# A change to a kernel

A Trainium2 kernel in raw Bass. Each change is traced through the code before it is run; then its result is given, and at the end why.

## The inputs

From the reference program:

~~~python
D_MODEL = 1024
BATCH = 1
SEQ = 256
DEPTH = 2
GRID_W = 64
CTX_LEN = 256
N_MIXERS = 4
EPS = 1e-6
ROPE_THETA = 10000.0
Q_BLOCK = 128
FNET_GROUPS = 8
FNET_GROUP_DIM = D_MODEL // FNET_GROUPS
DIFF_HEAD_DIM = 64
DIFF_HEADS = D_MODEL // (2 * DIFF_HEAD_DIM)
HGRN_EXPAND = 128
HGRN_HEADS = D_MODEL // HGRN_EXPAND
HGRN_HEAD_V = D_MODEL // HGRN_HEADS
HGRN_FORGET_DIM = HGRN_HEADS * HGRN_EXPAND
HGRN_CHUNK = 64
GQA_HEAD_DIM = 128
GQA_Q_HEADS = D_MODEL // GQA_HEAD_DIM
GQA_KV_HEADS = 2
GQA_GROUP = GQA_Q_HEADS // GQA_KV_HEADS
D_FF = -(-8 * D_MODEL // (3 * 256)) * 256
N_FNET_LAYERS = len(range(0, DEPTH, N_MIXERS))
N_DIFF_LAYERS = len(range(1, DEPTH, N_MIXERS))
N_HGRN_LAYERS = len(range(2, DEPTH, N_MIXERS))
N_GQA_LAYERS = len(range(3, DEPTH, N_MIXERS))
DEPTH_2 = 1
D_MIX = D_MODEL
D_LRU = D_MIX // 2
LRU_HEADS = 8
LRU_HEAD_DIM = D_LRU // LRU_HEADS
CONV_WIDTH = 4
LRU_C = 8.0
D_GLA = D_MIX - D_LRU
GLA_HEADS = 4
GLA_DV = D_GLA // GLA_HEADS
TOP_K = 2
def setup_inputs(seed=0):
    out = dict(first_inputs(seed))
    for name, value in second_inputs(seed + 1).items():
        if name != "x":
            out[name + "_2"] = value
    return out
def setup_inputs(seed=0):
    import zlib
    import numpy as np
    out = dict(_drawn_inputs(seed))
    spreads = {}
    factors = {'diff_q_gain': 3.458,
     'diff_k_gain': 4.78,
     'lru_br_2': 18.485,
     'lru_bi_2': 3.961,
     'gla_ba_2': 8.0,
     'b_coarse_2': 8.0,
     'b_fine_2': 8.0,
     'diff_subln_gain': 2.671}
    for name, (base, spread) in spreads.items():
        noise = np.random.default_rng([zlib.crc32(name.encode()), seed]).standard_normal(out[name].shape)
        drawn = base * np.exp(spread * noise) if base else spread * noise
        out[name] = __import__('jax').numpy.asarray(drawn.astype(out[name].dtype))
    for name, factor in factors.items():
        out[name] = (out[name] * factor).astype(out[name].dtype)
    return out
~~~

## The kernel

This version passes the check below. Parts that the changes do not touch are left out, as marked.

~~~python
import math
from contextlib import ExitStack
import numpy as np
import concourse.bass as bass
from concourse import mybir
F32 = mybir.dt.float32
F32R = mybir.dt.float32r
I32 = mybir.dt.int32
U32 = mybir.dt.uint32
ALU = mybir.AluOpType
ACT = mybir.ActivationFunctionType
AX = mybir.AxisListType.X
P = 128
D = 1024
KC = 8
L = 256
L2 = 512
DFF = 2816
FC = DFF // P
# ... lines 20 to 25 stand in the diff
RING2 = 18
SMALL_SLOT, TMP_SLOT = 17, 16
# ... lines 28 to 53 left out
NSM = 0
# ... lines 55 to 58 left out
DIN = (0, 4, 1, 5, 2, 6, 3, 7, 8, 9, 10, 11)
WIN = (0, 1, 4, 5, 6, 7, 2, 3, 8, 9)
SPLIT = [("fnet", b) for b in range(4)]
for _l in range(2):
    SPLIT += [("fin", _l, b) for b in range(22)] + [("fout", _l, half, kb) for half in range(2) for kb in range(6)]
    if _l == 0:
# ... lines 65 to 77 stand in the diff
for _m, _t in enumerate(SPLIT):
    STREAM.append(_t)
    if 1 <= _m - _first <= 24:
# ... lines 81 to 92 stand in the diff
        MOE += [(name, 2 * _p + i, kh) for name in ("eg", "eu") for kh in range(2) for i in range(2)]
    if _p >= 1:
        MOE += [("ed", 2 * _p - 2 + i, half) for half in range(2) for i in range(2)]
EARLY = {("win", WIN[5]): 0, ("win", WIN[6]): 1}
STREAM = [x for t in STREAM for x in [t] + ([MOE[EARLY[t]]] if t in EARLY else [])] + MOE[len(EARLY):]
# ... lines 98 to 105 stand in the diff
    what, b, _ = UNITS[u]
    return ("din", b if what == "q" else 4 + b)
class Signal:
    def __init__(self, sem, events):
        self.sem, self.value, self.count, self.total = sem, {}, 0, len(events)
# ... lines 111 to 113 left out
    def at(self, *name):
        return self.sem, self.value[name]
    def up(self, *name):
        self.count += 1
        assert self.value[name] == self.count, name
        return self.sem, 1
# ... lines 120 to 123 left out
        self.sem, self.count = sem, 0
    def up(self):
        self.count += 1
        return self.sem, 1
    def now(self):
        return self.sem, self.count
def program(nc, wblk, cols_d, cons_d, small_d, wa2_d, xin_d, xnat_d, dft_d, rope_d, out_d):
    ctx = ExitStack()
    with ctx:
# ... lines 133 to 136 left out
        def signal(name, events):
            return Signal(sem(name), events)
# ... lines 139 to 144 left out
        rst = sb("rst", [P, 2, L2])
# ... lines 146 to 148 left out
        pick = sb("pick", [P, 2, 32])
        tiny = sb("tiny", [P, 256])
# ... lines 151 to 153 left out
        def own(name, shape, dt=F32):
            g = nc.sbuf_tensor(name, shape, dt)
            stage.append(g)
            return g.__enter__()
# ... lines 158 to 171 left out
        FN = (L2, L)
        FH, FHID, FHSP, FSIL = [], [], [], []
        NSP = (2, 4)
        stage_sum = []
        def ffn_memory(layer):
            n = FN[layer]
            FH.append((own(f"Hh{layer}", [P, KC, n], F32R), own(f"Hl{layer}", [P, KC, n], F32R)))
            FHID.append(own(f"hid{layer}", [P, FC, L2]))
            FHSP.append(own(f"hsp{layer}", [P, NSP[layer], 2, n], F32R))
# ... lines 181 to 186 stand in the diff
        A4 = own("heads4", [P, 4, 2, L], F32R)
# ... lines 188 to 212 left out
        bank = [twin[i // 2][:, (i % 2) * 512:(i % 2 + 1) * 512] for i in range(8)]
# ... lines 214 to 221 left out
        cact = part(small, NSM, 2, KC, 32)
# ... lines 223 to 242 left out
        eps = lcol[:, 60:61]
        ident, ones = con("ident"), con("ones")
        LAT, CX = (0, L), (L, L2)
        NORM_N = (L2, L2, L2, L, L, L, L)
        NORM_SQ = (None, chunks(FHID[0]), part(att, 0, KC, L2), part(att, 2048, KC, L), narrow(FHID[1]), sq5, xg[:, 0, :, :])
        NORM_STREAMS = ((LAT, CX), (LAT, CX), (LAT, CX), (LAT,), (LAT,), (LAT,), (LAT,))
# ... lines 249 to 256 left out
        NORM_DST = (None, FH[0], AH, FH[1], XH, hM, hM)
        SUM_BANK = (None, 5, 3, 5, 3, 5, 4)
# ... lines 259 to 267 left out
        FILL = [14, 15, SMALL_SLOT, 7, 8, 9, 10, 11, 12, 13, 6, TMP_SLOT] + [(NPRE + i) % RING for i in range(RING)] + [4, 5]
        slots, landings, uses, earlier = {}, {}, {}, {}
        for n, tag in enumerate(STREAM):
            slot = FILL[MOE.index(tag) % RING2] if tag in MOE else sum(t not in MOE for t in STREAM[:n]) % RING
            slots[n], earlier[n], uses[slot] = slot, uses.get(slot, (None, 0))[0], (tag, uses.get(slot, (None, 0))[1] + 1)
            landings[n] = uses[slot][1]
        def landed(tag):
            n = PLACE[tag]
            return s_ring[slots[n]], 16 * landings[n]
        def block_of(tag):
            slot = slots[PLACE[tag]]
            if slot == SMALL_SLOT:
# ... lines 280 to 287 stand in the diff
            return block_of(SPLIT[m])[:, r], whi[:, m % 2, r], wlo[:, m % 2, r]
        events = []
        for m, t in enumerate(SPLIT):
            if t[0] in ("fnet", "fin"):
                mine = [[t + (0,)], [t + (1,)]]
            elif t[0] == "fout":
                kn = 4 if t[3] < 5 else 2
                mine = [[t[:3] + (4 * t[3] + kk,)] for kk in range(kn)]
                if t[1:] == (1, 1, 5):
                    mine = [[]]
                if t[3] == 5:
                    mine[-1:] = [[("fend",) + t[1:3] + (q,)] for q in range(4)]
            elif t[0] == "din" and t[1] < 4:
                mine = [[t + (0,)]]
            elif t[0] == "din":
                mine = [[t + (0,)], [t + (1,)]]
            elif t == ("wout", 3):
                mine = [[t + (0,)], [t]]
            else:
                mine = [[t]]
            mine[-1].append(("done", m))
            events += mine
        s_wmm = signal("weight_products", events)
        s_cond = signal("conditions_ready", [("c0",), ("c2",)])
# ... lines 312 to 322 stand in the diff
        def modulated(layer, s, chunk6):
# ... lines 324 to 329 left out
        s_root = signal("roots", [(r,) for r in range(1, 7)])
        triples = [(r, c, s) for r in (1, 2, 3, 4, 6) for c in range(KC) for s in range(len(NORM_STREAMS[r]))]
        s_ny = signal("normed", triples)
        s_nh = signal("normed_high", [t for t in triples if t[0] < 6])
        s_nl = signal("normed_low", [t for t in triples if 1 <= t[0] < 5])
# ... lines 335 to 435 left out
        d_sil = signal("d_gates", [(x, f) for x in range(NE) for f in range(4)])
# ... lines 437 to 442 stand in the diff
        zflat = Z.rearrange("p c s n -> p (c s n)")
# ... lines 444 to 537 left out
        def expert_block(tag):
            return block_of(tag).rearrange("p (k c) -> p k c", k=4)
# ... lines 540 to 553 stand in the diff
            def room(n):
                slot = slots[n]
                if slot == SMALL_SLOT:
                    e.wait_ge(*s_xp.at("wi", 1))
# ... lines 558 to 563 stand in the diff
                    e.wait_ge(*s_xv.end())
# ... lines 565 to 604 left out
        def pe(e):
            def warm(n, b):
                constants_only(e, n, b)
            def ada_rows(n, ks):
                layer, s = SETS[n]
                for k in ks:
                    tag = ("ada", layer, s, k)
                    w = block_of(tag)
                    e.wait_ge(*landed(tag))
                    if k == 0 and n:
                        e.wait_ge(*s_arow.at(n - 1))
                        if n == 1:
# ... lines 617 to 623 stand in the diff
                e.wait_ge(*s_arow.at(n - 1))
# ... lines 625 to 630 stand in the diff
                if n:
# ... lines 632 to 659 left out
            def turn_tokens(q):
                for t2 in range(2):
                    b = bank[TURN_BANK[t2, q]]
                    for k in range(4):
# ... lines 664 to 674 stand in the diff
            def mm3(out, w, x, start, stop, swap=False):
                for n, (i, j) in enumerate(((0, 0), (0, 1), (1, 0))):
# ... lines 677 to 720 left out
            for c in range(KC):
# ... lines 722 to 734 left out
                if c in MODS:
                    ada_rows(*MODS[c])
                if c == 1:
# ... lines 738 to 744 stand in the diff
                last = len(NORM_STREAMS[2 * layer + 1]) - 1
# ... lines 746 to 748 left out
                first = [parts(("fin", layer, 0), KC), None]
                for what, k in FIRST_PAIRS:
                    if first[what] is None:
# ... lines 752 to 757 stand in the diff
                        t = mm3(bank[2 * what + m][:, 0:n], [w[:, k, m * P:(m + 1) * P] for w in first[what]], [x[:, k, 0:n] for x in H],
                                k == 0, k == KC - 1)
                        if k == KC - 1:
                            t.then_inc(*s_wmm.up("fin", layer, what, m))
# ... lines 762 to 764 left out
                for bp in range(1, 11):
                    for what in range(2):
                        ws = parts(("fin", layer, 2 * bp + what), KC)
# ... lines 768 to 922 left out
            def first_units():
                ws = {}
                for u, k in FIRST_UNITS:
# ... lines 926 to 930 left out
                    if u == 0:
                        e.wait_ge(*s_nl.at(2, k, 1))
                    for m in range(2):
                        t4 = 2 * pr + m
                        for n, (i, j) in enumerate(((0, 0), (0, 1), (1, 0))):
                            t = e.matmul(bank[u][:, m * 256:(m + 1) * 256], AH[i][:, k, t4 * P:(t4 + 1) * P], ws[tag][j][:, k, :],
                                         start=k == 0 and m == 0 and n == 0, stop=k == KC - 1 and n == 2, skip_group_check=True)
# ... lines 938 to 950 stand in the diff
                if u == 10:
# ... lines 952 to 983 left out
                attention_out(c, range(4, KC))
# ... lines 985 to 995 stand in the diff
            def project(n, ms=range(2)):
                b = WIN[n]
                i = bank[n % 3]
                ws = parts(("win", b), KC)
                if n >= 3:
                    e.wait_ge(*s_xa.at("in", WIN[n - 3]))
# ... lines 1002 to 1079 left out
            def mixer_out(b, ks):
# ... lines 1081 to 1098 left out
                    if b == 3 and m == 0:
                        t.then_inc(*s_wmm.up("wout", 3, 0))
# ... lines 1101 to 1108 stand in the diff
                if k % 2 == 0:
                    low_quarter(("win", 0), k // 2)
                e.wait_ge(*s_nl.at(4, k, 0))
# ... lines 1112 to 1118 left out
            t.then_inc(*s_wmm.up("win", 0))
# ... lines 1120 to 1122 left out
                t = e.matmul(bank[3][:, m * L:(m + 1) * L], wa2[:, m * P:(m + 1) * P], glr[0:16, :], start=True, stop=True)
            t.then_inc(*s_xp.up("z"))
# ... lines 1125 to 1131 stand in the diff
            keys_turn()
# ... lines 1133 to 1332 left out
            def up(p):
                for i in range(2):
                    x = 2 * p + i
                    e.wait_ge(*d_selv.at(x))
                    e.wait_ge(*d_cta.at("comb"))
                    if p:
                        e.wait_ge(*d_hid.at(2 * p - 2, 3))
                    e.matmul(bank[4 + i][:, 0:L], selb[0:NE, :], combT[0:NE, :], start=True, stop=True).then_inc(*d_selp.up(x))
                all_tokens(p, "eg")
                all_tokens(p, "eu")
# ... lines 1343 to 1364 left out
        own_a = Chain(sem("act_own"))
        def act(e):
            at = [0]
            def split(upto):
                while at[0] < min(upto, 4 * len(SPLIT)):
                    m, h = divmod(at[0], 4)
                    at[0] += 1
                    w, hi, _ = quarter(m, h)
                    if h == 0:
                        e.wait_ge(*landed(SPLIT[m]))
                        if m >= 2:
                            e.wait_ge(*s_wmm.at("done", m - 2))
                    e.activation(hi, w, ACT.Copy).then_inc(*s_hi.up(m, h))
# ... lines 1378 to 1388 left out
                    square(r, c, ready)
# ... lines 1390 to 1396 stand in the diff
                for c in range(KC):
                    for s, (a, b) in enumerate(NORM_STREAMS[r]):
# ... lines 1399 to 1401 left out
                        e.activation(dst[:, c, a:b], NORM_SQ[r][:, c, a:b], ACT.Identity, bias=modcol(layer, s, chunk6, c)).then_inc(*s_nh.up(r, c, s))
# ... lines 1403 to 1405 left out
            e.wait_ge(*s_zero.at("cact"))
# ... lines 1407 to 1455 left out
            def ffn(layer, ready, after_norm, after_fin, after_block):
                n = FN[layer]
                nsp = NSP[layer]
                hid, hsp, sil = FHID[layer], FHSP[layer], FSIL[layer]
                def high_pair(half, k):
                    e.wait_ge(*s_hid.at(layer, k))
                    before = k - nsp if k >= nsp else FC - 1 - (FC - 1 - k) % nsp
                    if k >= nsp:
                        e.wait_ge(*s_wmm.at("fout", layer, half, before))
                    elif half and before < FC - 1:
                        e.wait_ge(*s_wmm.at("fout", layer, 0, before))
                    elif half:
                        e.wait_ge(*s_wmm.at("fend", layer, 0, 3))
# ... lines 1469 to 1476 stand in the diff
                    for what in range(2):
                        split(4 * (BLK["fin", layer, 2 * bp + what] + 2))
                        for m in range(2):
                            if what == 0:
                                e.wait_ge(*s_wmm.at("fin", layer, 2 * bp, m))
                                if bp:
                                    e.wait_ge(*s_hid.at(layer, 2 * bp - 2 + m))
                                e.activation(sil[:, m, 0:n], bank[(4 * bp + m) % 6][:, 0:n], ACT.Silu).then_inc(*s_sil.up(layer, bp, m))
                        if (bp, what) == (10, 0):
                            for k in range(nsp):
                                high_pair(0, k)
                        after_fin(2 * bp + what)
                for half in range(2):
                    pairs_done = 0 if half else nsp
                    for kb in range(6):
                        kn = 4 if kb < 5 else 2
                        m = BLK["fout", layer, half, kb]
                        for kk in range(kn):
                            while pairs_done < min(FC, 4 * kb + kk + nsp):
                                high_pair(half, pairs_done)
                                pairs_done += 1
                            split(4 * (m + 1) + (kk + 1) * (4 // kn))
                        after_block(6 * half + kb)
# ... lines 1500 to 1507 left out
            ffn(0, None, lambda: None,
# ... lines 1509 to 1517 stand in the diff
                dst = (qT if what == "q" else kT)[:, 2 * b:2 * b + 2, pr * L:(pr + 1) * L]
                e.wait_ge(*s_ut.at(u))
                e.activation(dst, unit_turned(u)[:, :].rearrange("p (h n) -> p h n", h=2), ACT.Copy).then_inc(*s_uk.up(u))
            for u in range(12):
# ... lines 1522 to 1525 left out
                e.wait_ge(*s_wmm.at(*unit_block(u), UNITS[u][2]))
# ... lines 1527 to 1599 left out
            def project(n):
# ... lines 1601 to 1618 left out
                else:
# ... lines 1620 to 1625 stand in the diff
            e.wait_ge(*s_xv.at("lam"))
            e.activation(se, se, ACT.Exp).then_inc(*own_a.up())
            e.wait_ge(*own_a.now())
            e.activation(o_, se, ACT.Ln, bias=1.0).then_inc(*s_xa.up("lam"))
# ... lines 1630 to 1736 left out
        def act_routed(e, last_squares):
            for p in range(NP + 1):
                q = p // 2
                if p < NP:
# ... lines 1741 to 1745 left out
                    if p >= 2:
# ... lines 1747 to 1753 stand in the diff
                        if p == NP and half:
# ... lines 1755 to 1758 left out
                        e.activation(osp[:, 0, half * 512:(half + 1) * 512], bank[6 + half][:, :], ACT.Copy,
                                     scale=gslot[:, (p - 1) % 2:(p - 1) % 2 + 1]).then_inc(*r_oh.up(p - 1, half))
# ... lines 1761 to 1782 left out
        def pool(e):
            e.memset(cact[:, :, :, :], 0.0).then_inc(*s_zero.up("cact"))
            e.memset(eps, EPS).then_inc(*s_zero.up("eps"))
            e.memset(pick[:, 0, 0:1], 1.0)
            e.memset(pick[:, 0, 1:32], 0.0)
# ... lines 1788 to 1807 stand in the diff
            e.wait_ge(*s_tab.at("scaled"))
            for i, name in enumerate(("qgain", "kgain")):
                for table, source, o in ((rotA, "cosr", 0), (rotB, "sinr", 128)):
                    gain = rop(name)[:, o:o + 128].rearrange("p (c d) -> p c d", c=2)
                    for m in range(2):
                        turn = rop(source)[:, 64 * m:64 * m + 64].rearrange("p (o d) -> p o d", o=1).to_broadcast([P, 2, 64])
                        for hh in range(2):
# ... lines 1815 to 1828 stand in the diff
                if pr == 0:
                    if u == 0:
                        e.wait_ge(*s_tab.at("made"))
                    e.tensor_tensor(z, y, rotA[:, 0 if what == "q" else 1, :], ALU.mult).then_inc(*s_ucos.up(u))
                    e.wait_ge(*s_ucos.at(u))
                    e.wait_ge(*s_usin.at(u))
                    e.tensor_tensor(z, z, usin[:, u % 2, :], ALU.add).then_inc(*s_uz.up(u))
# ... lines 1836 to 1868 stand in the diff
            def split(upto):
# ... lines 1870 to 1879 stand in the diff
                pv = turned_rows(n)[:, 0:32].rearrange("p (j g s) -> p s g j", j=4, g=4)
                for s in range(1 if layer == 2 else 2):
                    o = s * 48 + half * 16
                    e.tensor_tensor(mod[:, layer, o:o + 16].rearrange("p (g j) -> p g j", g=4), pv[:, s, :, :],
                                    col(f"ada{layer}", half * 16, 16).rearrange("p (g j) -> p g j", g=4), ALU.add).then_inc(*s_mod.up(n, s))
            def weigh(p, s):
# ... lines 1886 to 1888 left out
                if s == 0:
                    e.wait_ge(*landed(tag))
                    if k:
                        e.wait_ge(*s_adv.at(n, k - 1))
                    elif n > 3:
                        e.wait_ge(*s_adam.at("sum", n - 1))
                if k == 0:
                    t = e.tensor_scalar(ada_sums[s], w, c, None, ALU.mult)
                else:
# ... lines 1898 to 1903 stand in the diff
                t = e.tensor_tensor(NORM_SQ[r][:, c, 0:n], xT[:, c, 0:n], xT[:, c, 0:n], ALU.mult)
                t.then_inc(*(s_sqv.up(r, c) if c < KC - 1 else s_sql.up(r)))
            def merge(r, cs):
                n, sq = NORM_N[r], NORM_SQ[r]
                for c in cs:
# ... lines 1909 to 1911 left out
                    else:
                        e.wait_ge(*own_v.now())
# ... lines 1914 to 1917 left out
            def gains(r):
                layer, chunk6 = NORM_MOD[r]
                name, o = NORM_GAIN[r]
                for s in range(len(NORM_STREAMS[r])):
                    e.wait_ge(*modulated(layer, s, chunk6 + 1))
                    m = mod[:, layer, s * 48 + chunk6 * 8 + 8:s * 48 + chunk6 * 8 + 16]
                    t = e.scalar_tensor_tensor(NORM_A[r, s], m, 1.0, col(name, o, 8), ALU.add, ALU.mult)
                    if r:
# ... lines 1926 to 1936 stand in the diff
                    hi, lo = NORM_DST[r]
                    for s, (a, b) in enumerate(NORM_STREAMS[r]):
                        e.wait_ge(*s_nh.at(r, c, s))
                        e.scalar_tensor_tensor(lo[:, c, a:b], NORM_SQ[r][:, c, a:b], modcol(layer, s, chunk6, c), hi[:, c, a:b].bitcast(F32),
                                               ALU.add, ALU.subtract).then_inc(*s_nl.up(r, c, s))
                for c in range(KC):
# ... lines 1943 to 1950 stand in the diff
            e.wait_ge(s_dft, 16)
            e.wait_ge(*s_xroot.at(0))
            e.reciprocal(xrec, xsq).then_inc(*own_v.up())
            e.wait_ge(*own_v.now())
# ... lines 1955 to 2011 left out
            def ffn(layer, ready, after_fin, after_k, after_add):
# ... lines 2013 to 2016 left out
                def low_pair(half, k):
                    e.wait_ge(*s_hph.at(layer, half, k))
                    e.tensor_tensor(hsp[:, k % nsp, 1, 0:n], hid[:, k, 0:n], hsp[:, k % nsp, 0, 0:n].bitcast(F32),
# ... lines 2020 to 2026 stand in the diff
                        if (bp, what) == (10, 1):
                            for k in range(nsp):
                                low_pair(0, k)
                        for m in range(2):
                            if what == 1:
                                e.wait_ge(*s_wmm.at("fin", layer, 2 * bp + 1, m))
# ... lines 2033 to 2036 left out
                for half in range(2):
                    pairs_done = 2 if half else nsp
                    for kb in range(6):
# ... lines 2040 to 2047 left out
                        if kb == 5:
                            for q in range(4):
# ... lines 2050 to 2053 left out
                                for s in range(ns):
                                    r = slice(s * L, (s + 1) * L)
                                    e.scalar_tensor_tensor(xT[:, c, r], bank[c % 6][:, r], modcol(layer, s, 5, c), xT[:, c, r],
                                                           ALU.mult, ALU.add).then_inc(*s_fx.up(layer, c, s))
# ... lines 2058 to 2068 stand in the diff
                    square(2, 2 * j - 15, lambda c: e.wait_ge(*s_fx.at(0, c, 1)))
                if j == 10 and kk in (1, 2):
# ... lines 2071 to 2073 left out
            def added0(c):
                if c == 7:
# ... lines 2076 to 2082 stand in the diff
            e.tensor_tensor(tiny[:, 64:128], lr[:, 2, :], lr[:, 3, :], ALU.mult).then_inc(*own_v.up())
            e.wait_ge(*own_v.now())
            e.tensor_reduce(lcol[:, 0:2], tiny[:, 0:128].rearrange("p (a b) -> p a b", a=2), AX, ALU.add).then_inc(*s_lam.up("sum"))
            e.tensor_scalar(sgc, col("sg"), 1.0 - LAM_INIT, None, ALU.mult).then_inc(*s_lam.up("sg"))
            def norm_unit(u):
                what, b, pr = UNITS[u]
                ss, rs = usum[:, 8 * (u % 2):8 * (u % 2) + 8], urec[:, 8 * (u % 2):8 * (u % 2) + 8]
# ... lines 2090 to 2197 left out
            def early4(j, kk):
# ... lines 2199 to 2204 left out
            def added1(c):
                if c in (5, 6):
# ... lines 2207 to 2213 stand in the diff
                    split(4 * (BLK["win", b] + 2))
            def conv(i):
                e.wait_ge(*s_xa.at("in", i))
                e.wait_ge(*s_zero.at("lx"))
                for c in (2 * i, 2 * i + 1):
                    for k in range(3):
                        if k:
                            e.wait_ge(*own_v.now())
# ... lines 2222 to 2393 left out
            def own(t):
                t.then_inc(*own_v.up())
                e.wait_ge(*own_v.now())
# ... lines 2397 to 2446 left out
            def added_last(c):
                e.scalar_tensor_tensor(xT[:, c, 0:L], acc(c), modcol(2, 0, 5, c), xT[:, c, 0:L], ALU.mult, ALU.add).then_inc(*s_fin.up(c))
            with e.If(over == 0):
                dve_routed(e, added_last)
                normed(6)
# ... lines 2452 to 2458 stand in the diff
                    added_last(c)
                normed(6)
# ... lines 2461 to 2578 left out
    put("slot", np.tile(np.arange(64) + 1, (P, 1)))
# ... lines 2580 to 2681 left out
~~~

## The check

Each version is built for the chip and then run in the instruction-level simulator with its race detector on. The run must end, and the outputs must be finite and agree with the reference within bounds. A version can fail by a data race, a semaphore race, a deadlock, NaN or inf, wrong values, a read of memory that it has not written, or a refusal by the build. The simulator fills memory that was never written with NaN and refuses most reads of bytes that still belong to an earlier tile. The race detector takes semaphore waits and drains, with what follows from them, as order. Queue order serves between TensorE's matmuls and transposes, except in the row-tile case below; on another engine it does not order a compute instruction's write after an earlier compute instruction's read, whatever the distance. It also counts as data races, when nothing orders them, two engines on one PSUM bank and 32-partition quadrant, reads included; two matmuls from different row tiles of one tiling mode into one bank and quadrant; and two Pool instructions in which different Q7 cores both read or both write the same 16 partitions, the cores being counted from each operand's start partition. A wait on an engine's compute instruction covers its earlier compute instructions. Most reads of SBUF or PSUM bytes last written under another tensor's name are refused, padding included.

## Change 1, to the kernel above

~~~diff
--- before.py
+++ after.py
@@ -20,6 +20,7 @@
 NE = 32
 NP = NE // 2
 EPS = 1e-6
+LN_EXP = "natural_log_exp_and_others"
 LAM_INIT = 0.8 - 0.6 * math.exp(-0.3 * 1)
 BW = 2048
 RING = 4
@@ -65,13 +66,13 @@
         SPLIT += [("din", b) for b in DIN] + [("dout", b) for b in range(4)]
 SPLIT += [("win", b) for b in WIN] + [("wout", b) for b in range(4)]
 BLK = {t: m for m, t in enumerate(SPLIT)}
-POOL_ALL = [BLK["fin", 0, 1], BLK["din", DIN[1]], BLK["fin", 1, 1]]
-def pool_quarters(m):
-    return (0, 1, 2, 3) if m in POOL_ALL else ()
-def dve_quarters(m):
-    return () if m in POOL_ALL else (0, 1, 2, 3)
 def width(tag):
     return BW // 2 if tag[0] == "fout" and tag[3] == 5 else BW
+WEIGHED = {(0, 2 + i): (("fin", 0, 3 * i + 3), 3 * i + 2) for i in range(6)}
+WEIGHED.update({(1, 1 + i): (("fin", 0, 2 * i + 19), 2 * i + 18) for i in range(2)})
+WEIGHED.update({(1, 3 + i): (("fout", 0, j // 6, j % 6), (j, kk)) for i, (j, kk) in enumerate(((3, 1), (4, 1), (6, 1), (7, 1), (8, 1)))})
+WEIGHED.update({(2, 1 + i): (("fin", 1, 2 * i + 4), 2 * i + 4) for i in range(7)})
+PE_ROWS = {n: range(8) if n < 3 else range(2) if n == 6 else range(1) for n in (0, 1, 2, 6, 7, 8)}
 STREAM = [("ada", 0, 0, k) for k in range(6)]
 FRONT = {0: [(0, 6), (0, 7)] + [(1, k) for k in range(5)], 1: [(1, k) for k in range(5, 8)], 2: [(2, k) for k in range(5)], 3: [(2, k) for k in range(5, 8)]}
 _first = BLK["fin", 0, 0]
@@ -81,12 +82,10 @@
         STREAM.append(("ada", 1) + divmod(_m - _first - 1, 8))
     if _t[0] == "fnet":
         STREAM += [("ada", 0, s, k) for s, k in FRONT.get(_t[1], ())]
-    for _after, _s, _ks in ((("din", DIN[1]), 0, range(3)), (("din", DIN[2]), 0, (3,)), (("din", DIN[3]), 0, (4,)), (("din", DIN[4]), 0, (5,)),
-                            (("din", DIN[5]), 0, (6,)), (("din", DIN[6]), 0, (7,)), (("fin", 1, 1), 1, range(3)), (("fin", 1, 2), 1, (3,)), (("fin", 1, 3), 1, (4,)),
-                            (("fin", 1, 4), 1, (5,)), (("fin", 1, 5), 1, (6,)), (("fin", 1, 6), 1, (7,)), (("win", WIN[0]), 2, range(4)),
-                            (("win", WIN[1]), 2, (4,)), (("win", WIN[2]), 2, (5,)), (("win", WIN[3]), 2, (6,)), (("win", WIN[4]), 2, (7,))):
+    for _after, _s, _ks in ((("din", DIN[1]), 0, range(2)), (("fin", 1, 1), 1, range(1)), (("win", WIN[0]), 2, range(1))):
         if _t == _after:
             STREAM += [("ada", 2, _s, k) for k in _ks]
+    STREAM += [("ada", 2, _s, k) for (_s, k), where in WEIGHED.items() if _t == where[0]]
 MOE = []
 for _p in range(NP + 1):
     if _p < NP:
@@ -98,8 +97,8 @@
 PLACE = {t: n for n, t in enumerate(STREAM)}
 NBLK = len(STREAM)
 LAST = MOE[-4:]
-FIRST_PAIRS = [(0, 0), (0, 1), (0, 2), (1, 0), (0, 3), (0, 4), (1, 1), (0, 5), (0, 6), (1, 2), (0, 7)] + [(1, k) for k in range(3, KC)]
-FIRST_UNITS = [x for k in range(KC) for x in [(0, k)] + [(1, k // 2), (2, k // 2)] * (k % 2 and k < 7)] + [(u, k) for k in range(3, KC) for u in (1, 2)]
+FIRST_PAIRS = [(0, 0), (1, 0), (0, 1), (1, 1), (0, 2), (0, 3), (1, 2), (0, 4), (0, 5), (0, 6), (0, 7)] + [(1, k) for k in range(3, KC)]
+FIRST_UNITS = [(u, k) for k in range(4) for u in range(3)] + [(0, 4), (0, 5), (1, 4), (2, 4), (0, 6), (1, 5), (0, 7), (2, 5)] + [(u, k) for k in (6, 7) for u in (1, 2)]
 UNITS = [x for b in range(4) for x in (("q", b, 0), ("k", b, 0), ("k", b, 1))]
 TURNED = [u for u, x in enumerate(UNITS) if x[2] == 0]
 def unit_block(u):
@@ -181,6 +180,8 @@
             FSIL.append(own(f"sil{layer}", [P, 2, n]))
             if layer == 0:
                 stage_sum.append(own("stream_sum", [P, BW]))
+                stage_sum.append(own("last_sum6", [P, BW]))
+                stage_sum.append(own("last_sum7", [P, BW]))
             give_back(2)
         ffn_memory(0)
         AH = (own("Hh", [P, KC, L2], F32R), own("Hl", [P, KC, L2], F32R))
@@ -280,8 +281,7 @@
                 return small[:, NSM - 1024:NSM + 1024]
             return ring[:, slot, :] if slot < RING else flat(tmp) if slot == TMP_SLOT else ring2[:, slot - RING, :]
         s_hi = signal("weights_high", [(m, h) for m in range(len(SPLIT)) for h in range(4)])
-        s_lov = signal("weights_low_dve", [(m, h) for m in range(len(SPLIT)) for h in dve_quarters(m)])
-        s_log = signal("weights_low_pool", [(m, h) for m in range(len(SPLIT)) for h in pool_quarters(m)])
+        s_lov = signal("weights_low", [(m, h) for m in range(len(SPLIT)) for h in range(4)])
         def quarter(m, h):
             n = width(SPLIT[m]) // 4
             r = slice(h * n, (h + 1) * n)
@@ -312,11 +312,12 @@
         s_zero = signal("cleared", [("cact",), ("eps",), ("pick",), ("lx",), ("sT",)])
         events = []
         for n, (layer, s) in enumerate(SETS):
-            mine = [[("sum", n)]] if layer == 1 else [[(n, k)] for k in range(8)]
+            mine = [[(n, k)] for k in PE_ROWS.get(n, ())] + [[("sum", n)]] * (layer > 0)
             mine[-1].append(("rows", n))
             events += mine
         s_adam = signal("ada_products", events)
         s_adv = signal("ada_weighted", [(n, k) for n in (3, 4, 5) for k in range(8)])
+        s_adw = signal("ada_last_weighted", [(6 + s, k) for s, k in WEIGHED])
         s_arow = signal("ada_rows", [(n,) for n in range(9)])
         s_adat = signal("ada_columns", [(n,) for n in range(9)])
         s_mod = signal("modulation", [(n, s) for n in range(9) for s in range(1 if n >= 6 else 2)])
@@ -437,6 +438,7 @@
         d_hid = signal("d_hidden", [(x, f) for x in range(NE) for f in range(4)])
         d_hw = signal("d_hidden_weighted", [(x, f) for x in range(NE) for f in range(4)])
         ada_sums = [tmp.rearrange("p a n -> p (a n)"), stage_sum[0][:, :]]
+        last_sums = {6: stage_sum[1][:, :], 7: stage_sum[2][:, :], 8: ada_sums[0]}
         cd, sd = dft[:, 0:P], dft[:, P:2 * P]
         fbase = dft[:, 256:768].rearrange("p (t n) -> p t n", t=2)
         xsq, xrec = tiny[:, 0:4], tiny[:, 4:8]
@@ -540,14 +542,11 @@
         def acc(c):
             return bank[c // 2][:, (c % 2) * L:(c % 2 + 1) * L]
         def low_parts(e, m):
-            if dve_quarters(m):
-                e.wait_ge(*s_lov.at(m, dve_quarters(m)[-1]))
-            else:
-                e.wait_ge(*s_log.at(m, pool_quarters(m)[-1]))
+            e.wait_ge(*s_lov.at(m, 3))
         def sync(e):
             def used(tag):
                 if tag[0] == "ada":
-                    signal = s_adv if tag[1] == 1 else s_adam
+                    signal = s_adv if tag[1] == 1 else s_adw if tag[1] == 2 and tag[2:] in WEIGHED else s_adam
                     e.wait_ge(*signal.at(3 * tag[1] + tag[2], tag[3]))
                 else:
                     low_parts(e, BLK[tag])
@@ -558,6 +557,8 @@
                     e.wait_ge(*s_adat.at(8))
                 elif slot < RING:
                     used(earlier[n])
+                elif slot in (14, 15):
+                    e.wait_ge(*s_adam.at("rows", slot - 8))
                 elif slot == 7:
                     e.wait_ge(*s_xp.end())
                     e.wait_ge(*s_xa.end())
@@ -617,7 +618,7 @@
                             e.wait_ge(*s_mod.at(0, 1))
                     for g in range(4):
                         t = e.matmul(bank[7][32 * g:32 * g + 32, :], cact[:, 1 if layer == 2 else 0, k, :], w[:, g * 512:(g + 1) * 512],
-                                     start=k == 0, stop=k == 7)
+                                     start=k == 0, stop=k == 7, skip_group_check=layer == 2)
                     t.then_inc(*s_adam.up(n, k))
             def ada_sum(n):
                 e.wait_ge(*s_adv.at(n, 7))
@@ -625,6 +626,12 @@
                 for s in range(2):
                     for g in range(4):
                         t = e.matmul(bank[7][32 * g:32 * g + 32, :], pick[:, s, :], ada_sums[s][:, g * 512:(g + 1) * 512], start=s == 0, stop=s == 1)
+                t.then_inc(*s_adam.up("sum", n))
+            def last_sum(n):
+                e.wait_ge(*s_adw.at(n, 7))
+                for g in range(4):
+                    t = e.matmul(bank[7][32 * g:32 * g + 32, :], pick[:, 0, :], last_sums[n][:, g * 512:(g + 1) * 512],
+                                 start=False, stop=True, skip_group_check=True)
                 t.then_inc(*s_adam.up("sum", n))
             def ada_cols(n):
                 e.wait_ge(*s_arow.at(n))
@@ -664,11 +671,7 @@
                         t = e.transpose(b[:, k * P:(k + 1) * P], zM[:, 4 * q + k, t2 * P:(t2 + 1) * P], ident)
                     t.then_inc(*s_htr.up(t2, q))
             def low_quarter(tag, h):
-                m = BLK[tag]
-                if h in dve_quarters(m):
-                    e.wait_ge(*s_lov.at(m, h))
-                else:
-                    e.wait_ge(*s_log.at(m, h))
+                e.wait_ge(*s_lov.at(BLK[tag], h))
             def parts(tag, k):
                 m = BLK[tag]
                 return [w[:, m % 2, 0:width(tag)].rearrange("p (k c) -> p k c", k=k) for w in (whi, wlo)]
@@ -738,7 +741,16 @@
                     ada_cols(1)
             ada_cols(2)
             sums(1)
-            warm(6, 7)
+            warm(3, 7)
+            def first_products(layer, ws, x):
+                n, r, last = FN[layer], 2 * layer + 1, len(NORM_STREAMS[2 * layer + 1]) - 1
+                e.wait_ge(*s_nh.at(r, 0, last))
+                for m in range(2):
+                    for i in range(2):
+                        e.matmul(bank[m][:, 0:n], ws[i][:, 0, m * P:(m + 1) * P], x[0][:, 0, 0:n], start=i == 0, stop=False)
+                e.wait_ge(*s_nl.at(r, 0, last))
+                for m in range(2):
+                    e.matmul(bank[m][:, 0:n], ws[0][:, 0, m * P:(m + 1) * P], x[1][:, 0, 0:n], start=False, stop=False)
             def ffn(layer, around, after_chunk, after_block):
                 n = FN[layer]
                 H, hsp = FH[layer], FHSP[layer]
@@ -752,6 +764,9 @@
                         first[what] = parts(("fin", layer, what), KC)
                     if k % 2 == 0:
                         low_quarter(("fin", layer, what), k // 2)
+                    if (what, k) == (0, 0):
+                        first_products(layer, first[0], H)
+                        continue
                     if what == 0:
                         e.wait_ge(*s_nl.at(2 * layer + 1, k, last))
                     for m in range(2):
@@ -938,13 +953,11 @@
                     if k == KC - 1:
                         t.then_inc(*s_wmm.up(*tag, pr))
             sums(2)
-            ada_rows(6, range(3))
-            warm(5, 6)
+            ada_rows(6, range(2))
+            last_sum(6)
             first_units()
-            UNIT_ROWS = {3: (3,), 5: (4,), 6: (5,), 8: (6,), 9: (7,)}
             for u in range(3, 12):
                 unit(u)
-                ada_rows(6, UNIT_ROWS.get(u, ()))
                 if u == 3:
                     turn_unit(0)
                 turn_unit(u - 2)
@@ -985,11 +998,9 @@
             for c in range(4, KC):
                 attention_out(c, range(KC))
             def around():
-                ada_rows(7, range(3))
-                warm(3, 6)
+                ada_rows(7, range(1))
+                last_sum(7)
             def after_chunk(p, m):
-                if m and 2 <= p < 7:
-                    ada_rows(7, (p + 1,))
                 if m and p == 9:
                     ada_cols(7)
             ffn(1, around, after_chunk, lambda j: None)
@@ -1101,8 +1112,8 @@
                 if ks[-1] == KC - 1:
                     t.then_inc(*s_wmm.up("wout", b))
             sums(4)
-            ada_rows(8, range(4))
-            warm(2, 2)
+            ada_rows(8, range(1))
+            last_sum(8)
             e.wait_ge(*s_xv.at("wll"))
             ws = parts(("win", 0), KC)
             for k in range(KC):
@@ -1125,7 +1136,6 @@
             warm(2, 4)
             for n in range(1, 5):
                 project(n)
-                ada_rows(8, (n + 3,))
             lru_gates()
             project(5)
             ada_cols(8)
@@ -1390,7 +1400,9 @@
             def root(r):
                 n = NORM_N[r]
                 e.wait_ge(*s_sum.at(r))
-                e.activation(rst[:, 0, 0:n], bank[SUM_BANK[r]][:, 0:n], ACT.Sqrt, bias=eps, scale=1.0 / D).then_inc(*s_root.up(r))
+                e.activation(rst[:, 0, 0:n], bank[SUM_BANK[r]][:, 0:n], ACT.Ln, bias=eps, scale=1.0 / D).then_inc(*own_a.up())
+                e.wait_ge(*own_a.now())
+                e.activation(rst[:, 0, 0:n], rst[:, 0, 0:n], ACT.Exp, scale=-0.5).then_inc(*s_root.up(r))
             def high(r):
                 layer, chunk6 = NORM_MOD[r]
                 dst = NORM_DST[r] if r == 5 else NORM_DST[r][0]
@@ -1469,8 +1481,9 @@
                     e.activation(hsp[:, k % nsp, 0, 0:n], hid[:, k, 0:n], ACT.Copy).then_inc(*s_hph.up(layer, half, k))
                 if layer:
                     squares(3, ready, (6,))
+                e.preload_act_table_set(LN_EXP)
+                split(4 * BLK["fin", layer, 1] + (2 if layer else 4))
                 root(2 * layer + 1)
-                split(4 * (BLK["fin", layer, 1] + 1))
                 high(2 * layer + 1)
                 after_norm()
                 for bp in range(11):
@@ -1509,9 +1522,10 @@
                 lambda p: arow_of(2 + p // 8) if p in (8, 16) else None, early2)
             split(4 * (BLK["din", DIN[0]] + 1))
             e.wait_ge(*s_hpl.at(0, 1, 7))
+            e.preload_act_table_set(LN_EXP)
             squares(2, lambda c: e.wait_ge(*s_fx.at(0, c, 1)), (4, 5, 6))
+            split(4 * (BLK["din", DIN[1]] + 1))
             root(2)
-            split(4 * (BLK["din", DIN[1]] + 1))
             high(2)
             def keep_unit(u):
                 what, b, pr = UNITS[u]
@@ -1620,6 +1634,7 @@
                     t = e.activation(gg[:, 2 * b - 16:2 * b - 14, :], ps, ACT.Silu)
                 t.then_inc(*s_xa.up("in", b))
             e.activation(wls[:, 0, :], sml("wlr"), ACT.Copy).then_inc(*s_xa.up("wlh"))
+            e.preload_act_table_set(LN_EXP)
             squares(4, lambda c: e.wait_ge(*s_fx.at(1, c, 0)), (4, 5, 6))
             root(4)
             high(4)
@@ -1747,7 +1762,7 @@
                         e.wait_ge(*s_rel.at("ed", 2 * p - 3, 1))
                     e.activation(hidT[:, p % 2, :, :], bank[4][:, :].rearrange("p (k n) -> p k n", k=4), ACT.Copy).then_inc(*r_hidT.up(p))
                     if p == NP - 1:
-                        e.activation(tiny[:, 204:205], eps, ACT.Sqrt)
+                        e.preload_act_table_set(LN_EXP)
                 if 1 <= p <= NP:
                     e.wait_ge(*r_gs.at(p - 1))
                     for half in range(2):
@@ -1788,20 +1803,9 @@
             e.memset(pick[:, 1, 0:1], 0.0)
             e.memset(pick[:, 1, 1:2], 1.0)
             e.memset(pick[:, 1, 2:32], 0.0).then_inc(*s_zero.up("pick"))
-            at = [0]
-            def split(upto):
-                while at[0] < min(upto, len(SPLIT)):
-                    m = at[0]
-                    at[0] += 1
-                    for h in pool_quarters(m):
-                        w, hi, lo = quarter(m, h)
-                        e.wait_ge(*s_hi.at(m, h))
-                        e.tensor_tensor(lo, w, hi.bitcast(F32), ALU.subtract).then_inc(*s_log.up(m, h))
-            split(1)
             for c in range(KC):
                 e.wait_ge(*s_d2h.at(c))
                 e.tensor_tensor(yl[:, c, :], fsum[:, c % 2, :, :].rearrange("p s n -> p (s n)"), yh[:, c, :].bitcast(F32), ALU.subtract).then_inc(*s_d2l.up(c))
-            split(BLK["fout", 0, 0, 4] + 1)
             e.wait_ge(*s_adam.at("sum", 5))
             e.wait_ge(s_rope_in, 16)
             e.tensor_scalar(rop("qgain"), rop("qgain"), 0.125, None, ALU.mult).then_inc(*s_tab.up("scaled"))
@@ -1815,14 +1819,9 @@
                             r = (2 * m + hh) * 128
                             t = e.tensor_tensor(table[:, i, r:r + 128].rearrange("p (c d) -> p c d", c=2), turn, gain, ALU.mult)
             t.then_inc(*s_tab.up("made"))
-            split(BLK["din", DIN[2]] + 1)
             for u in range(12):
                 what, b, pr = UNITS[u]
-                if pr == 0:
-                    split(BLK[unit_block(u)] + 2)
                 y, z = uy[:, u % 2, :], uz[:, u % 2, :]
-                if u == 2:
-                    split(BLK["din", DIN[3]] + 1)
                 e.wait_ge(*s_uy.at(u))
                 if u >= 2:
                     e.wait_ge(*s_ut.at(u - 2))
@@ -1836,33 +1835,25 @@
                 else:
                     gain = rop("kgain")[:, 0:128].rearrange("p (o n) -> p o n", o=1).to_broadcast([P, 4, 128])
                     e.tensor_tensor(z.rearrange("p (a n) -> p a n", a=4), y.rearrange("p (a n) -> p a n", a=4), gain, ALU.mult).then_inc(*s_uz.up(u))
-            for b in range(4):
-                split(BLK["din", 8 + b] + 2)
-            split(BLK["win", 0] + 1)
             e.wait_ge(*s_ny.at(4, KC - 1, 0))
             e.wait_ge(*s_nh.at(4, KC - 1, 0))
             e.wait_ge(*s_nl.at(4, KC - 1, 0))
             e.memset(lx[:, :, 0:3], 0.0).then_inc(*s_zero.up("lx"))
             e.memset(rst[:, :, :], 0.0).then_inc(*s_zero.up("sT"))
-            split(BLK["win", 7] + 1)
             e.wait_ge(*s_xa.at("e3"))
             e.tensor_tensor(ke, flat(gk), ge, ALU.mult).then_inc(*s_xg.up("ke"))
-            split(BLK["win", 2] + 1)
             e.wait_ge(*s_xa.at("wi", 1))
             e.wait_ge(*s_xv.at("cv", 3))
             e.tensor_tensor(fli, fli, fxc, ALU.mult).then_inc(*s_xg.up("gx"))
-            split(BLK["win", 8] + 1)
             for c in range(4):
                 e.wait_ge(*s_xv.at("scan", c))
                 e.wait_ge(*s_xa.at("in", 2 + c // 2))
                 e.tensor_tensor(mix[:, c, :], la[:, c, :], ly_[:, c, :], ALU.mult).then_inc(*s_xg.up("y", c))
-            split(BLK["win", 9] + 1)
             for m in range(2):
                 v2 = mix[:, 4 + 2 * m:6 + 2 * m, :]
                 e.wait_ge(*s_xa.at("oh", 2 * m + 1))
                 e.wait_ge(*s_xv.at("kd"))
                 e.tensor_tensor(msq[:, 1 + m, :].rearrange("p (a b) -> p a b", a=2), v2, v2, ALU.mult).then_inc(*s_xg.up("osq", m))
-            split(len(SPLIT))
         own_v = Chain(sem("dve_own"))
         def dve(e):
             at = [0]
@@ -1870,10 +1861,9 @@
                 while at[0] < min(upto, 4 * len(SPLIT)):
                     m, h = divmod(at[0], 4)
                     at[0] += 1
-                    if h in dve_quarters(m):
-                        w, hi, lo = quarter(m, h)
-                        e.wait_ge(*s_hi.at(m, h))
-                        e.tensor_tensor(lo, w, hi.bitcast(F32), ALU.subtract).then_inc(*s_lov.up(m, h))
+                    w, hi, lo = quarter(m, h)
+                    e.wait_ge(*s_hi.at(m, h))
+                    e.tensor_tensor(lo, w, hi.bitcast(F32), ALU.subtract).then_inc(*s_lov.up(m, h))
             def mods(n):
                 layer, half = SETS[n]
                 e.wait_ge(*s_adat.at(n))
@@ -1898,6 +1888,20 @@
                     t = e.scalar_tensor_tensor(ada_sums[s], w, c, ada_sums[s], ALU.mult, ALU.add)
                 if s:
                     t.then_inc(*s_adv.up(n, k))
+            def weigh_last(s, k):
+                tag, n = ("ada", 2, s, k), 6 + s
+                w, c, total = block_of(tag), cact[:, 1, k, 0:1], last_sums[6 + s]
+                e.wait_ge(*landed(tag))
+                if k == PE_ROWS[n][-1] + 1:
+                    t = e.tensor_scalar(total, w, c, None, ALU.mult)
+                else:
+                    e.wait_ge(*s_adw.at(n, k - 1))
+                    t = e.scalar_tensor_tensor(total, w, c, total, ALU.mult, ALU.add)
+                t.then_inc(*s_adw.up(n, k))
+            def weigh_at(when, ss):
+                for (s, k), where in WEIGHED.items():
+                    if s in ss and where[1] == when:
+                        weigh_last(s, k)
             def square(r, c, ready):
                 n = NORM_N[r]
                 ready(c)
@@ -1926,11 +1930,10 @@
                         t.then_inc(*own_v.up())
                 if r == 0:
                     t.then_inc(*s_a0.up(0))
-            def normed(r):
+            def normed(r, after_six=lambda: None):
                 n = NORM_N[r]
+                e.wait_ge(*own_v.now())
                 e.wait_ge(*s_root.at(r))
-                e.reciprocal(rst[:, 0, 0:n], rst[:, 0, 0:n]).then_inc(*own_v.up())
-                e.wait_ge(*own_v.now())
                 pair = 1 <= r < 5
                 def low(c):
                     layer, chunk6 = NORM_MOD[r]
@@ -1943,8 +1946,10 @@
                     for s, (a, b) in enumerate(NORM_STREAMS[r]):
                         y = (hM if r == 6 else NORM_SQ[r])[:, c, a:b]
                         e.scalar_tensor_tensor(y, xT[:, c, a:b], NORM_A[r, s][:, c:c + 1], rst[:, 0, a:b], ALU.mult, ALU.mult).then_inc(*s_ny.up(r, c, s))
-                    if pair and c:
-                        low(c - 1)
+                    if pair and c != 1:
+                        low(max(c - 1, 0))
+                    if pair and c == 5:
+                        after_six()
                 if pair:
                     low(KC - 1)
             e.wait_ge(s_cols, 16)
@@ -2020,7 +2025,9 @@
                                     ALU.subtract).then_inc(*s_hpl.up(layer, half, k))
                 if layer == 0:
                     gains(1)
-                normed(2 * layer + 1)
+                second = 4 * BLK["fin", layer, 1]
+                split(second + 2)
+                normed(2 * layer + 1, lambda: split(second + 3))
                 for bp in range(11):
                     for what in range(2):
                         split(4 * (BLK["fin", layer, 2 * bp + what] + 2))
@@ -2058,11 +2065,14 @@
                                 after_add(c)
             def ada_fin(p, m):
                 weigh(p, m)
+                if m:
+                    weigh_at(p, (0, 1))
                 if m and p in (10, 18):
                     mods(2 + p // 8)
             def ada_fout(j, kk):
                 if j < 2 and kk % 2:
                     weigh(22 + j, kk // 2)
+                weigh_at((j, kk), (1,))
                 if (j, kk) == (5, 0):
                     mods(5)
                 if j in (8, 9) and kk == 3:
@@ -2076,7 +2086,9 @@
                     square(2, 7, lambda c: e.wait_ge(*s_fx.at(0, c, 1)))
             e.wait_ge(*s_zero.at("cact"))
             ffn(0, None, ada_fin, ada_fout, added0)
-            normed(2)
+            second = 4 * BLK["din", DIN[1]]
+            split(second + 2)
+            normed(2, lambda: split(second + 3))
             lr = rop("lamrow").rearrange("p (a b) -> p a b", a=4)
             e.wait_ge(s_rope_in, 16)
             e.tensor_tensor(tiny[:, 0:64], lr[:, 0, :], lr[:, 1, :], ALU.mult).then_inc(*own_v.up())
@@ -2207,7 +2219,12 @@
                     merge(4, (c - 1,))
                 if c == 7:
                     square(4, 7, lambda c: e.wait_ge(*s_fx.at(1, c, 0)))
-            ffn(1, None, lambda p, m: mods(7) if (p, m) == (10, 1) else None, early4, added1)
+            def ada_fin1(p, m):
+                if m:
+                    weigh_at(p, (2,))
+                if (p, m) == (10, 1):
+                    mods(7)
+            ffn(1, None, ada_fin1, early4, added1)
             def project(n):
                 b = WIN[n]
                 if n < 9:
@@ -2452,7 +2469,6 @@
             with e.Else():
                 s_fin.count -= KC
                 s_ny.count -= KC
-                own_v.count -= 1
                 dve_dense(e)
                 e.wait_ge(*s_rel.end())
                 for c in range(KC):
~~~

### Trace

1. Hunks in order.
- `LN_EXP` is added.
- The Pool/DVE quarter tables go; `WEIGHED`, `PE_ROWS`, new stream positions and new `FIRST_PAIRS`/`FIRST_UNITS` come.
- Two `[P, BW]` stage tensors, `last_sum6` and `last_sum7`, are added. `s_log` is dropped, and `s_lov` covers all quarters.
- `s_adam` gains a sum event for sets 6 to 8. `s_adw` is new.
- `last_sums` maps 6, 7 and 8. `used` picks `s_adw`. Slots 14 and 15 wait on rows 6 and 7.
- PE: bank 7 groups of layer 2 close with `last_sum`. `first_products` is new for banks 0 and 1.
- ACT: `root` becomes Ln then Exp through `own_a`. Table preloads are added, and splits move around `root`.
- Pool: all splits are removed.
- DVE: `weigh_last` and `weigh_at` are new. `normed` loses its reciprocal and gains `after_six`. Splits are placed before `normed`. The `own_v.count -= 1` is removed.

2. Do the `WEIGHED` keys and `PE_ROWS` cover k = 0..7? Set 6: PE does 0 and 1, DVE does 2..7. Set 7: PE does 0; DVE does 1, 2 and then 3..7. Set 8: PE does 0, DVE does 1..7. Each row is counted once. The first weighted row, `k == PE_ROWS[n][-1] + 1`, is 2, 1 and 1, so each sum starts with a plain multiply that writes its tensor.

3. Does `s_adw.up` meet its asserted order? Layer 0 runs at p = 2, 5, 8, 11, 14, 17, then 18 and 20, then (3,1), (4,1), (6,1), (7,1), (8,1). Layer 1 runs at p = 4, 6, ..., 16. This is the insertion order of the dictionary, so the assertion holds.

4. Can the four-slot ring stall on these blocks? At p = 2 the stream holds `fin 3`, the layer-1 ada block 2, then `("ada",2,0,2)`. The block four places back is `fin 2`, whose low parts DVE has written by p = 2, since the loop splits through block p+1. For layer 1 at p = 6 the stream reads `fin 4`, ada, `fin 5`, `fin 6`, ada. `fin 7` reuses the slot of the ada weighed at p = 4. The last one, p = 16, has the same spacing. No cycle there.

5. Bank 7: `ada_rows(6, range(2))` opens with `start=k == 0`, and `last_sum(6)` follows at once with `start=False`. Set 7 has k = 0 and then the sum, and so has set 8. The removed `warm` calls stood between, and nothing new separates them. By the Trainium skill's PSUM page, a matmul without the first flag adds where the bit is set. All four column tiles were written by k = 0 on the same columns. `pick[:, 0, :]` has 1 in column 0 only, and the scalar `cact[:, 1, k, 0:1]` is column 0, so row 0 receives the sum. The arithmetic is sound.

6. Memory of the sums: `last_sum7` is written in layer 0 and read in `around()` of layer 1. The attention layout and `give_back` are left out. The new waits `s_adam.at("rows", slot - 8)` for 14 and 15 match an overlay on those slots. Whether attention tensors reach that high cannot be seen, so this stays open.

7. `root`: Ln writes `rst`, `own_a` is incremented and waited on, then Exp with -0.5 gives the reciprocal root. DVE drops its reciprocal, and `e.wait_ge(*own_v.now())` still covers `gains`. The value is the same. For r = 6 the count of `own_a` across the ACT If/Else lies in left-out lines. DVE no longer increments in `normed`, so removing `own_v.count -= 1` agrees.

8. `low` order: c = 0 gives low(0), c = 1 none, c = 2 gives low(1), ..., c = 7 gives low(6), and the end gives low(7). That is the order of `s_nl`. low(0) waits on `s_nh(r,0,s)`, which of this loop's signals needs only `s_ny(r,0,s)`. No cycle.

9. `first_products`: per m, hi·hi with start, then lo·hi, then hi·lo, for k = 0. For `what == 0` the banks are 0 and 1. Three products are formed, as in `mm3`. The first new pair (1,0) starts banks 2 and 3. `low_quarter` for (0,0) comes before it. Every low part at k = 0 is ready after `s_nl`.

10. Does `after_six` find its high quarter? Layer 0: ACT runs `split(4 * BLK["fin", layer, 1] + (2 if layer else 4))`, which is all four quarters, before `root(1)`. DVE's `split(second + 3)` at c = 5 needs `s_hi(m, 2)`, already issued ahead of `high(1)`. For `normed(2)`, ACT runs `split(4 * (BLK["din", DIN[1]] + 1))` before `root(2)`, again all four. Both are satisfied.

11. Layer 1: the ACT bound is `4*BLK["fin",1,1] + 2`. With m = BLK["fin",1,1], the loop `while at[0] < upto` ends after (m,0) and (m,1). ACT then issues `root(3)` and the whole of `high(3)`. Quarter (m,2) comes only at `split(4 * (BLK["fin", layer, 2 * bp + what] + 2))` inside the bp loop, after `high(3)`.

12. The DVE side of layer 1: `second = 4m`. `split(4m+2)` takes quarters 0 and 1, which is fine. In `normed(3)` the trips c = 0..4 issue `s_ny(3,c,0)` and the lows. At c = 5 it issues `s_ny(3,5,0)` and low(4), then calls `after_six`, that is `split(4m+3)`. This executes `e.wait_ge(*s_hi.at(m, 2))`. `s_ny(3,6,0)` and `s_ny(3,7,0)` come later in the DVE stream.

13. Can ACT reach (m,2) meanwhile? `high(3)` runs `e.activation(dst[:, c, a:b], NORM_SQ[r][:, c, a:b], ...)` for c = 0..7. At c = 6 its input is what DVE writes with `s_ny.up(3,6,0)`. The wait line is in a small left-out part, but without it this read would be unordered in the passing kernel. ACT therefore stops at c = 6 and DVE stops after c = 5. The skill describes both queues as strict FIFO, so neither can pass its stalled instruction.

14. Could ACT have split (m,2) before `ffn(1)`? That needs `s_wmm.at("done", m-2)`, the completion of `dout 3`, and the landing of the block. Some ACT attention lines are left out. The bound with `2 if layer` would then do nothing, and it is written to hold quarters 2 and 3 back. The printed `high` and `root` carry no split in their changed lines. The cycle stands unless an unseen earlier split already passed that point.

15. Other places: the Pool splits go together with every `s_log` wait, in `low_parts` and in `low_quarter`. `after_six` is only reached for `pair` norms. Norm 4 uses the empty default, so it adds no cycle.

16. Weighing: the open risks are the lifetime of `last_sum7` and the ACT branch count. The wait at step 12 is met on every schedule: DVE waits for the third high quarter of `fin 1 1` while ACT waits for `s_ny(3,6,0)`. The forecast is a hang at the start of the second feed-forward layer.

Verdict before the run: it deadlocks (chance of passing: 21 in 100).

### Result

The version deadlocked.

~~~text
DeadlockException: Deadlock detected!
simulate(): machine quiescent with 35 timeline(s) still parked — deadlock:
  core 0 I-10818: parked on SemWait { wait: SyncWait { sync_type: semaphore, id: 153, ant_name: Some("normed_low"), wait_mode: sem_ge_imm, wait_value: Some(38), wait_reg: None }, receive_overhead_ns: 29 }
  core 0 I-1781: parked on SemWait { wait: SyncWait { sync_type: semaphore, id: 151, ant_name: Some("normed"), wait_mode: sem_ge_imm, wait_value: Some(39), wait_reg: None }, receive_overhead_ns: 8 }
[cut]
~~~

## Trying a fix

Steps 11 to 13 found this fault. Of the two parked waits printed before the cut, `normed` 39 is 32 + 7, ACT's wait for (3, 6, 0); `normed_low` 38 is 32 + 6, PE's wait for (3, 5, 0). ACT's bound `2 if layer` withholds the quarter; issuing it before `root` needs no new wait.

~~~diff
--- before.py
+++ after.py
@@ -1483,5 +1483,5 @@
                     squares(3, ready, (6,))
                 e.preload_act_table_set(LN_EXP)
-                split(4 * BLK["fin", layer, 1] + (2 if layer else 4))
+                split(4 * (BLK["fin", layer, 1] + 1))
                 root(2 * layer + 1)
                 high(2 * layer + 1)
~~~

ACT now issues all four high quarters before `root(3)` and `high(3)`, so the DVE call `split(second + 3)` finds quarter 2 and goes on to trips 6 and 7. Only quarter 0 carries landing and buffer waits, so quarters 2 and 3 add none. Hidden risks remain: the lifetime of `last_sum7`, the reuse of `tmp` for set 8 and the `own_a` count across the unseen ACT branch. They weigh less than the closed cycle. Chance of passing: 82 in 100.

The patched version passed the check.

The pass confirms that the withheld high quarter closed the cycle. The patch cures it: quarter 2 no longer sits behind `high(3)`. It gives up the hold-back of quarters 2 and 3 on ACT before `root(3)`. By the printed code, shortening the bound in `after_six` for layer 1 would serve too. That the wait for `normed` is ACT's rests on a left-out line of `high`, and no parked wait of DVE is printed before the cut. The patched version was not run on a chip.

## Why change 1 failed

The deciding rule is in the code's semaphore waits, with the Trainium skill's strict FIFO for ScalarE and VectorE queues: a wait cannot be met by work queued behind a wait that it holds up itself. Before the change, `normed` held no split between its trips, and ACT issued all four quarters of the block before `high`. A chip would hang too (not run).

The trace in hindsight. The forecast of a deadlock was right, and by the real cause; steps 11 to 13 decided it. Step 13 assumed an unprinted wait in `high`, and step 14 left open an unseen earlier split of (m,2); the deadlock and the pass of the patched version bear out the one and rule out the other. The open points of steps 6 and 7, the lifetime of `last_sum7` and the `own_a` count across If and Else, rested on left-out lines. They stand in the patched version as well, which met no fault there under this check.

To carry over. When a split or similar callback is moved into the middle of a producer loop, compare its bound with what the partner engine issues before its own matching loop, separately for each layer. If the callback waits for work queued behind a consumer of the loop's later trips, the two in-order engines block each other.
